# A change to a kernel

A Trainium2 kernel in Tile for eight cores. Each change is traced through the code before it is run; then its result is given, and at the end why.

## The inputs

From the reference program:

~~~python
D_MODEL = 1024
BATCH = 1
SEQ = 1024
DEPTH = 2
A_HEADS = 8
A_HEAD_DIM = 64
A_WIDTH = A_HEADS * A_HEAD_DIM
IDX_HEADS = 8
IDX_DIM = 64
TOPK_MAX = 256
Q_BLOCK = 128
REL_BUCKETS = 32
REL_MAX_DIST = 128
B_HEADS = 4
B_KEY_DIM = 64
B_VAL_DIM = 128
B_KEY_WIDTH = B_HEADS * B_KEY_DIM
B_VAL_WIDTH = B_HEADS * B_VAL_DIM
GATE_RANK = 16
GATE_NORMALIZER = 16.0
GLA_CHUNK = 64
LRU_WIDTH = D_MODEL
LRU_BLOCKS = 4
LRU_BLOCK_DIM = LRU_WIDTH // LRU_BLOCKS
CONV_WIDTH = 4
LRU_C = 8.0
EPS = 1e-6
N_EVEN = (DEPTH + 1) // 2
N_ODD = DEPTH // 2
EVEN_SPLIT_SIZES = (
    A_WIDTH, A_WIDTH, A_WIDTH, A_WIDTH,
    IDX_HEADS * IDX_DIM, IDX_DIM, IDX_HEADS,
    B_KEY_WIDTH, B_KEY_WIDTH, B_VAL_WIDTH,
    B_VAL_WIDTH, GATE_RANK,
)
EVEN_IN = sum(EVEN_SPLIT_SIZES)
MIX_WIDTH_EVEN = A_WIDTH + B_VAL_WIDTH
kernel_name = "hybrid_dsa_gla_rglru_sandwich"
_drawn_inputs = setup_float32
def setup_float32(seed: int = 0) -> dict:
    key = jax.random.key(0)
    ks = jax.random.split(key, 20)
    f32 = jnp.float32
    def nrm(k, shape, scale):
        return jax.random.normal(k, shape, f32) * scale
    u = jax.random.uniform(ks[16], (N_ODD, LRU_WIDTH), f32, 0.9, 0.999)
    a0 = u ** (1.0 / LRU_C)
    return {
        'x': nrm(ks[0], (BATCH, SEQ, D_MODEL), 1.0),
        'rel_bias': nrm(ks[1], (REL_BUCKETS, A_HEADS), 0.2),
        'pre_norm': 1.0 + nrm(ks[2], (DEPTH, D_MODEL), 0.05),
        'post_norm': 1.0 + nrm(ks[3], (DEPTH, D_MODEL), 0.05),
        'even_w_in': nrm(ks[4], (N_EVEN, D_MODEL, EVEN_IN), D_MODEL ** -0.5),
        'even_gate_w2': nrm(ks[5], (N_EVEN, GATE_RANK, B_KEY_WIDTH), GATE_RANK ** -0.5),
        'even_gate_b2': nrm(ks[6], (N_EVEN, B_KEY_WIDTH), 0.1),
        'even_w_out': nrm(ks[7], (N_EVEN, MIX_WIDTH_EVEN, D_MODEL), MIX_WIDTH_EVEN ** -0.5),
        'odd_w_in': nrm(ks[8], (N_ODD, D_MODEL, 2 * LRU_WIDTH), D_MODEL ** -0.5),
        'odd_conv_w': nrm(ks[9], (N_ODD, CONV_WIDTH, LRU_WIDTH), CONV_WIDTH ** -0.5),
        'odd_conv_b': nrm(ks[10], (N_ODD, LRU_WIDTH), 0.02),
        'odd_w_a': nrm(ks[11], (N_ODD, LRU_BLOCKS, LRU_BLOCK_DIM, LRU_BLOCK_DIM), LRU_BLOCK_DIM ** -0.5),
        'odd_b_a': nrm(ks[12], (N_ODD, LRU_WIDTH), 0.02),
        'odd_w_x': nrm(ks[13], (N_ODD, LRU_BLOCKS, LRU_BLOCK_DIM, LRU_BLOCK_DIM), LRU_BLOCK_DIM ** -0.5),
        'odd_b_x': nrm(ks[14], (N_ODD, LRU_WIDTH), 0.02),
        'odd_lambda': jnp.log(a0) - jnp.log1p(-a0),
        'odd_w_out': nrm(ks[15], (N_ODD, LRU_WIDTH, D_MODEL), LRU_WIDTH ** -0.5),
    }
def setup_float32(seed=0):
    import zlib
    import numpy as np
    out = dict(_drawn_inputs(seed))
    spreads = {}
    factors = {'rel_bias': 3.087, 'odd_b_a': 22.387, 'odd_b_x': 8.0}
    for name, (base, spread) in spreads.items():
        noise = np.random.default_rng([zlib.crc32(name.encode()), seed]).standard_normal(out[name].shape)
        drawn = base * np.exp(spread * noise) if base else spread * noise
        out[name] = __import__('jax').numpy.asarray(drawn.astype(out[name].dtype))
    for name, factor in factors.items():
        out[name] = (out[name] * factor).astype(out[name].dtype)
    return out
def setup_inputs():
    return {k: jnp.asarray(v).astype(jnp.bfloat16) for k, v in setup_float32(0).items()}
~~~

## The kernel

This version passes the check below. Parts that the changes do not touch are left out, as marked.

~~~python
import contextlib
import math
import numpy as np
import ml_dtypes
import concourse.bass as bass
from concourse import mybir
dt = mybir.dt
A = mybir.AluOpType
F = mybir.ActivationFunctionType
X = mybir.AxisListType.X
BF, FP = dt.bfloat16, dt.float32
GROUPS = [list(range(8))]
NEG = -1.0e30
TOPK = 256.0
N_BISECT = 11
# ... lines 16 to 18 left out
def _bucket(n):
    n = np.maximum(n, 0)
    nf = np.maximum(n, 1).astype(np.float32)
    large = 16 + (np.log(nf / np.float32(16)) / np.float32(math.log(8.0)) * np.float32(16)).astype(np.int32)
    return np.where(n < 16, n, np.minimum(large, 31))
def _consts():
    bf = ml_dtypes.bfloat16
    p = np.arange(128)
# ... lines 27 to 40 stand in the diff
    b = _bucket(d)
    for i in range(384):
        if d[i] >= 0:
# ... lines 44 to 57 stand in the diff
    pid_pool = nc.gpsimd.partition_id()
    pid_dve = nc.vector.partition_id()
    x_d = ins["x"]
    w_in = ins["even_w_in"]
    ET = mybir.EngineType
    es = contextlib.ExitStack()
    with es:
# ... lines 65 to 70 left out
        def T(shape, dtype, name, **k):
            return P.tile(shape, dtype, name=name, **k)
        def L(shape, dtype, name, **k):
            return stage[0].tile(shape, dtype, name=name, **k)
        es0 = contextlib.ExitStack()
        stage[0] = es0.enter_context(tc.sbuf_pool(name="layer0", bufs=1))
        def big(name):
            return PS.tile([128, 1024], FP, name=name, tag="big", bufs=2)
        def sm(name, shape=(128, 512), dtype=FP):
            return PS.tile(list(shape), dtype, name=name, tag="sm", bufs=4)
        def after(load, inst):
            tc.add_manual_dep(load.ins, inst.ins.name,
                              mybir.DependencyInfo(mybir.DependencyClass.Sync, mybir.DependencyReason.DATA), reason="load order")
        def behind(inst, first):
            tc.add_manual_dep(inst.ins, first.ins.name,
                              mybir.DependencyInfo(mybir.DependencyClass.NoSync, mybir.DependencyReason.DATA), reason="issue order")
        def load(dst, src):
            return nc.sync.dma_start(out=dst, in_=src)
        def wsl(lo, hi):
            return w_in[0, :, lo:hi].rearrange("(k p) f -> p k f", p=128)
        x = T([128, 1024], BF, "x")
        load(x[:], x_d[0, :, :])
        ident = T([128, 128], BF, "ident")
        load(ident[:], ident_d[:, :])
        prm = T([56, 128], BF, "prm")
        load(prm[0:16, :], ins["pre_norm"][:, :].rearrange("l (k p) -> (l k) p", p=128))
        w_ik = L([128, 8, 72], BF, "w_ik")
        load(w_ik[:], wsl(2560, 2632))
        w_lr = L([128, 8, 16], BF, "w_lr")
        load(w_lr[:], wsl(4168, 4184))
# ... lines 101 to 118 stand in the diff
        nc.gpsimd.memset(ones1[:], 1.0)
# ... lines 120 to 125 stand in the diff
        nc.vector.memset(wt[:], 0.0)
        def warm(n, size=128):
            pw = sm("pw")
            for _ in range(n):
                nc.tensor.matmul(pw[:, 0:size], lhsT=wt[:, 0:128], rhs=wt[:, 0:size], start=True, stop=True)
        ident32 = T([128, 128], FP, "ident32")
        nc.gpsimd.tensor_copy(ident32[:], ident[:])
# ... lines 133 to 141 left out
        def rstd_of(ss, n, name):
# ... lines 143 to 145 left out
            last_pow[0] = nc.gpsimd.tensor_tensor(out=r[:], in0=v[:], in1=mhalf[:].to_broadcast(list(ss.shape)), op=A.pow)
            return r
        def rstd2(src, name, scale=1.0):
            sa = T([128, 2], FP, name + "s")
            nc.scalar.activation(junk[:, 0:512], src[:, 0:512], F.Square, scale=scale / 32.0, accum_out=sa[:, 0:1])
            nc.vector.tensor_tensor_reduce(out=junk[:, 512:1024], in0=src[:, 512:1024], in1=src[:, 512:1024], scale=scale * scale / 1024.0, scalar=0.0,
                                           op0=A.mult, op1=A.add, accum_out=sa[:, 1:2])
            v = T([128, 1], FP, name + "v")
            rr = T([128, 1], FP, name + "r")
# ... lines 155 to 169 stand in the diff
            return dst
        streams = iter(range(100))
        def allgather(dst, src):
            with tc.high_priority(), tc.collective(replica_groups=GROUPS, shared_outs=[dst], sems=1, stream=next(streams)) as cc:
                (r,) = cc.sems
                inc = cc.remote_dma_broadcast_einops(dst, src, remote_sem=r, repeat="R p f -> S p R f")
                cc.wait_inc(r, inc, acquire=[dst])
        r0 = rstd2(x, "r0")
        pow0 = last_pow[0]
# ... lines 179 to 181 left out
        npre = T([128, 2, 8], FP, "npre")
        nc.vector.tensor_copy(npre[:].rearrange("p a b -> p (a b)"), pprm[:])
        xT = transposed(x, npre[:, 0, :], "xT")
# ... lines 185 to 211 left out
        iw = T([128, 8], FP, "iw")
        nc.vector.tensor_copy(iw[:], pik[:, 64:72])
        xn0 = T([128, 1024], BF, "xn")
        nc.vector.tensor_scalar(out=xn0[:], in0=x[:], scalar1=r0[:], scalar2=None, op0=A.mult)
        warm(4)
# ... lines 217 to 219 left out
        nc.scalar.activation(sp[:], pgl[:], F.Softplus, scale=-1.0)
        lam_sp = T([128, 8], FP, "lam_sp")
        nc.scalar.activation(lam_sp[:], prmT[:, 16:24], F.Softplus, scale=-1.0)
# ... lines 223 to 284 stand in the diff
                h = 2 * h2 + par
                pil = sm("pil")
                nc.tensor.matmul(pil[:], lhsT=iqT[:, par, h2, :], rhs=ikT[:, hf * 4:hf * 4 + 4, :], start=True, stop=True)
                rl = W2.tile([128, 512], BF, name="rl", tag="rl", bufs=4)
                rls[hf, h] = rl
                if par == 0:
                    nc.scalar.activation(rl[:], pil[:], F.Relu)
                else:
# ... lines 293 to 360 stand in the diff
        pGc = sm("pGc", (128, 2, 256))
        nc.tensor.matmul(pGc[:, 0, :], lhsT=usb[:, 0:128], rhs=sp[:], start=True, stop=True)
        nc.tensor.matmul(pGc[:, 1, :], lhsT=usb[:, 128:256], rhs=sp[:], start=True, stop=True)
        eq = L([128, 256], FP, "eq")
        ek = L([128, 256], FP, "ek")
# ... lines 366 to 372 stand in the diff
        U_own = L([128, 130], FP, "U_own")
        nc.scalar.copy(U_own[:, 128:130], pgt[:, :, 0])
        gmid = T([128, 2], FP, "gmid")
        nc.scalar.copy(gmid[:], pgt[:, :, 1])
        pq = sm("pq", (128, 4, 128))
        def q_chunk(c):
            for k in range(8):
                nc.tensor.matmul(pq[:, c, :], lhsT=WQ[:, k, c * 128:(c + 1) * 128], rhs=xnT[:, k, :], start=(k == 0), stop=(k == 7))
# ... lines 381 to 385 left out
        ev_qT = nc.scalar.copy(qT[:], pq[:])
        pv = sm("pv", (128, 8, 64))
        for k in range(8):
            nc.tensor.matmul(pv[:], lhsT=xnT[:, k, :], rhs=WK[:, k, 512:1024], start=(k == 0), stop=(k == 7))
        nc.scalar.copy(v1v[:, :, 0:64], pv[:])
        VG = L([128, 8, 520], BF, "VG")
        allgather(VG[:], v_own[:])
# ... lines 393 to 399 stand in the diff
        def e_block(j):
            pl = big("pl")
            for par in range(2):
                for h2 in range(4):
                    b0 = par * 64
                    nc.tensor.matmul(pl[:, par * 512 + h2 * 128:par * 512 + (h2 + 1) * 128], lhsT=KG[b0:b0 + 64, j, h2 * 128:(h2 + 1) * 128],
                                     rhs=qT[b0:b0 + 64, h2, :], start=True, stop=True)
            for par in range(2):
                ev = nc.scalar.activation(E[par][:, 1 + j].rearrange("p a b -> p (a b)"), pl[:, par * 512:(par + 1) * 512], F.Exp, scale=0.125)
# ... lines 409 to 411 left out
        ld_ag = load(w_ag[:], wsl(1536, 2048))
        after(ld_ag, ev_e0)
        e_block(1)
        pqk = sm("pqk")
        for k in range(8):
            nc.tensor.matmul(pqk[:], lhsT=xnT[:, k, :], rhs=w_b[:, k, 0:512], start=(k == 0), stop=(k == 7))
# ... lines 418 to 424 stand in the diff
        for k in range(8):
# ... lines 426 to 437 stand in the diff
            nc.tensor.matmul(pU[r0_:r0_ + 64, h // 2, :], lhsT=kt[:, h * 64:(h + 1) * 64], rhs=bv[:, h * 128:(h + 1) * 128],
                             start=True, stop=True)
        nc.scalar.copy(U_own[:, 0:128].bitcast(BF), pU[:].rearrange("p a b -> p (a b)"))
        UG = L([128, 8, 130], FP, "UG")
        allgather(UG[:], U_own[:])
# ... lines 443 to 448 left out
        w_bg = L([128, 8, 512], BF, "w_bg")
        ld_bg = load(w_bg[:], wsl(3656, 4168))
# ... lines 451 to 464 stand in the diff
                nc.tensor.matmul(pg[:], lhsT=xnT[:, k, :], rhs=wt[:, k, :], start=(k == 0), stop=(k == 7))
            return pg
        def gate_act(pg, name):
            th = L([128, 512], BF, "th" + name)
            nc.scalar.activation(th[:], pg[:], F.Tanh, scale=0.5)
            return th
        def gate_mul(pg, th, name):
# ... lines 472 to 492 stand in the diff
            pA = sm("pA", (128, 2, 128))
            b0 = par * 64
            for g in range(2):
                nc.tensor.matmul(pA[:, g, :], lhsT=qkT[b0:b0 + 64, 2 + g, :], rhs=qkT[b0:b0 + 64, g, :], start=True, stop=True)
# ... lines 497 to 502 stand in the diff
        cum = T([128, 2, 8], FP, "cum")
        for p2 in range(2):
# ... lines 505 to 510 stand in the diff
        pavs = [sm("pav0", (128, 4, 65)), sm("pav1", (128, 4, 65))]
        rsum = T([128, 8], FP, "rsum")
        def gated(h):
            nc.vector.scalar_tensor_tensor(out=mixin[:, h * 64:(h + 1) * 64], in0=pavs[h % 2][:, h // 2, 0:64], scalar=rsum[:, h:h + 1],
                                           in1=sag[:, h * 64:(h + 1) * 64], op0=A.mult, op1=A.mult)
        def attend(h):
            par, h2 = h % 2, h // 2
# ... lines 518 to 523 left out
        def in_range(par):
            o1 = T([128, 4], FP, f"o1{par}")
            o2 = T([128, 4], FP, f"o2{par}")
            nc.vector.tensor_scalar(out=o1[:], in0=pavs[par][:, :, 64], scalar1=1e-15, scalar2=None, op0=A.is_ge)
            nc.vector.tensor_scalar(out=o2[:], in0=pavs[par][:, :, 64], scalar1=1e30, scalar2=None, op0=A.is_le)
            nc.vector.tensor_tensor_reduce(out=o2[:], in0=o1[:], in1=o2[:], scale=1.0, scalar=0.0, op0=A.mult, op1=A.add, accum_out=okc[:, par:par + 1])
        attend(0)
# ... lines 531 to 542 stand in the diff
        pgb = gate_mm(w_bg, "b")
        thb = gate_act(pgb, "b")
        attend(3)
        pS = sm("pS", (128, 2, 128))
        for j in range(7):
            nc.tensor.matmul(pS[:], lhsT=ident[:], rhs=US[:, j], start=(j == 0), stop=(j == 6))
        Sb = L([128, 4, 128], BF, "Sb")
        behind(nc.gpsimd.memset(Sb[:], 0.0), pow0)
        nc.scalar.copy(Sb[0:64, 0::2, :], pS[0:64])
        nc.scalar.copy(Sb[64:128, 1::2, :], pS[64:128])
        attend(5)
        po = sm("po", (128, 4, 128))
        for h in range(4):
# ... lines 556 to 562 stand in the diff
        in_range(0)
# ... lines 564 to 578 stand in the diff
            for q in range(4):
# ... lines 580 to 593 stand in the diff
        lg = ea[:, 0:2304].bitcast(FP)
        trf = ea[:, 2304:4352].rearrange("p (h t) -> p h t", h=8)
        Pf = eb[:, 0:1024]
        PfT = eb[:, 1024:2048].rearrange("p (c q) -> p c q", c=8)
# ... lines 598 to 600 left out
        for grp in range(2):
            with tc.If(unsafe > 0):
                if grp == 0:
                    load(trf, raw_band)
                    nc.vector.memset(lg[:, 0:128], 0.0)
                    nc.vector.tensor_scalar(out=msk, in0=sel[:], scalar1=-1.0, scalar2=-NEG, op0=A.add, op1=A.mult)
                for h in range(grp * 4, grp * 4 + 4):
                    b0, h2 = (h % 2) * 64, h // 2
                    plf = big("plf")
                    for hf in range(2):
                        nc.tensor.matmul(plf[:, hf * 512:(hf + 1) * 512], lhsT=qT[b0:b0 + 64, h2, :],
                                         rhs=KG[b0:b0 + 64, hf * 4:hf * 4 + 4, h2 * 128:(h2 + 1) * 128], start=True, stop=True)
                    nc.scalar.activation(lg[:, 128:1152], plf[:], F.Copy, scale=0.125)
                    win = lg[:, bass.ds(pid_dve * 128, 256)]
                    nc.vector.tensor_tensor(out=win, in0=win, in1=trf[:, h, ::-1], op=A.add)
                    nc.vector.tensor_tensor(out=lg[:, 128:1152], in0=lg[:, 128:1152], in1=msk, op=A.add)
                    nc.vector.tensor_reduce(out=mx[:], in_=lg[:, 128:1152], axis=X, op=A.max)
                    nc.vector.tensor_scalar(out=mx[:], in0=mx[:], scalar1=-1.0, scalar2=None, op0=A.mult)
                    nc.scalar.activation(Pf, lg[:, 128:1152], F.Exp, bias=mx[:])
                    for hf in range(2):
                        ptf = sm("ptf", (128, 4, 128), BF)
                        for c in range(4):
                            nc.tensor.transpose(ptf[:, c, :], Pf[:, (hf * 4 + c) * 128:(hf * 4 + c + 1) * 128], ident[:])
                        nc.scalar.copy(PfT[:, hf * 4:hf * 4 + 4], ptf[:])
                    pvf = sm("pvf", (128, 65))
                    for c in range(8):
                        nc.tensor.matmul(pvf[:], lhsT=PfT[:, c, :], rhs=VG[:, c, h * 65:(h + 1) * 65], start=(c == 0), stop=(c == 7))
                    nc.vector.reciprocal(rs[:], pvf[:, 64:65])
                    nc.vector.scalar_tensor_tensor(out=mixin[:, h * 64:(h + 1) * 64], in0=pvf[:, 0:64], scalar=rs[:],
# ... lines 630 to 641 stand in the diff
        brow = L([1, 3, 1024], BF, "brow")
        for i, n in enumerate(["odd_conv_b", "odd_b_a", "odd_b_x"]):
            load(brow[0:1, i, :], ins[n][0:1, :])
        w_ax = L([128, 2, 8, 256], BF, "w_ax")
        load(w_ax[:, 0], ins["odd_w_a"][0].rearrange("n (k p) e -> p (n k) e", p=128))
        load(w_ax[:, 1], ins["odd_w_x"][0].rearrange("n (k p) e -> p (n k) e", p=128))
        w_oo = L([128, 8, 1024], BF, "w_oo")
        load(w_oo[:], ins["odd_w_out"][0].rearrange("(k p) f -> p k f", p=128))
        np1 = L([128, 1024], BF, "npost1")
        load(np1[:], ins["post_norm"][1:2, :].partition_broadcast(128))
        H2 = [slice(0, 512), slice(512, 1024)]
        def sumsq2(srcs, name, scale=1.0):
            sa = T([128, 2], FP, name + "s")
            for i, one in enumerate(srcs):
                nc.scalar.activation(junk[:, H2[i]], one, F.Square, scale=scale / 32.0, accum_out=sa[:, i:i + 1])
            v = T([128, 1], FP, name + "v")
            rr = T([128, 1], FP, name + "r")
# ... lines 659 to 669 stand in the diff
        hT = T([128, 8, 128], BF, "hT1", tag="hT1")
        for hf in range(2):
            pt = sm("pthT1", (128, 4, 128), BF)
            for q in range(4):
                k = hf * 4 + q
                nc.tensor.transpose(pt[:, q, :], x1b[:, k * 128:(k + 1) * 128], ident[:])
            nc.vector.tensor_tensor(out=hT[:, hf * 4:hf * 4 + 4, :], in0=pt[:],
                                    in1=npre[:, 1, hf * 4:hf * 4 + 4].unsqueeze(2).to_broadcast([128, 4, 128]), op=A.mult)
# ... lines 678 to 695 left out
        for hf in range(2):
# ... lines 697 to 703 left out
        for hf in range(2):
# ... lines 705 to 724 left out
        for hf in range(2):
# ... lines 726 to 738 left out
        for hf in range(2):
# ... lines 740 to 751 left out
        for hf in range(2):
            sl = slice(hf * 4, hf * 4 + 4)
# ... lines 754 to 769 left out
        for hf in range(2):
            sl = slice(hf * 4, hf * 4 + 4)
# ... lines 772 to 805 left out
        for hf in range(2):
# ... lines 807 to 813 left out
~~~

## The check

Each version is built for the chip and then run in the instruction-level simulator with its race detector on. The run must end, and the outputs must be finite and agree with the reference within bounds. A version can fail by a data race, a semaphore race, a deadlock, NaN or inf, wrong values, a read of memory that it has not written, or a refusal by the build. The simulator fills memory that was never written with NaN and refuses most reads of bytes that still belong to an earlier tile. Tile gives a tile its slot at its first write; tiles of one tag take their slots in the order in which the code first writes them, while other ready work may be reordered; a deadlock over slots is found when the kernel is built.

## Change 1, to the kernel above

~~~diff
--- before.py
+++ after.py
@@ -27,14 +27,6 @@
     j = np.arange(2048)
     cmask = np.where(j[None, :] - 1024 <= p[:, None], 0.0, BIGNEG).astype(bf)
     ident = np.eye(128, dtype=np.float32).astype(bf)
-    tp, t = p[:, None], p[None, :]
-    le = (tp <= t).astype(np.float32)
-    mid = (tp <= 63).astype(np.float32) * np.ones((1, 128), np.float32)
-    u = np.zeros((128, 258), np.float32)
-    u[:, 0:128] = -(le - mid) / 16.0
-    u[:, 128:256] = -(tp > t).astype(np.float32) / 16.0
-    u[:, 256] = -1.0 / 16.0
-    u[:, 257] = -(p <= 63).astype(np.float32) / 16.0
     jj = np.arange(384)
     d = jj - 127
     oneh = np.zeros((32, 384), np.float32)
@@ -44,14 +36,13 @@
             oneh[b[i], i] += 1.0
             oneh[31, i] -= 1.0
     pm = (np.arange(8)[None, :] < np.arange(8)[:, None]).astype(np.float32)
-    return cmask, ident, u, oneh.astype(bf), pm
+    return cmask, ident, oneh.astype(bf), pm
 def kernel(tc, ins, outs):
     nc = tc.nc
     out = outs[0]
-    cmask_np, ident_np, u_np, oneh_np, pm_np = _consts()
+    cmask_np, ident_np, oneh_np, pm_np = _consts()
     cmask_d = nc.inline_tensor(cmask_np, name="c_cmask")
     ident_d = nc.inline_tensor(ident_np, name="c_ident")
-    u_d = nc.inline_tensor(u_np, name="c_u")
     oneh_d = nc.inline_tensor(oneh_np, name="c_oneh")
     pm_d = nc.inline_tensor(pm_np, name="c_pm")
     pid_sp = nc.sync.partition_id()
@@ -101,18 +92,16 @@
         w2 = L([17, 256], BF, "w2")
         load(w2[0:16, :], ins["even_gate_w2"][0, :, :])
         load(w2[16:17, :], ins["even_gate_b2"][0:1, :])
+        relb = L([32, 8], BF, "relb")
+        load(relb[:], ins["rel_bias"][:, :])
+        oneh = L([32, 384], BF, "oneh")
+        load(oneh[:], oneh_d[:, :])
         load(prm[16:24, :], ins["odd_lambda"][0, :].rearrange("(k p) -> k p", p=128))
         load(prm[24:56, :], ins["odd_conv_w"][0].rearrange("j (k p) -> (j k) p", p=128))
         WQ = T([128, 8, 1024], BF, "WQ", tag="WQ")
         load(WQ[:, :, 512:1024], wsl(2048, 2560))
-        usb = L([128, 258], FP, "usb")
-        load(usb[:], u_d[:, :])
         pm = T([128, 8], FP, "pm")
         load(pm[:], pm_d[bass.ds(pid_sp, 1), :].partition_broadcast(128))
-        relb = L([32, 8], BF, "relb")
-        load(relb[:], ins["rel_bias"][:, :])
-        oneh = L([32, 384], BF, "oneh")
-        load(oneh[:], oneh_d[:, :])
         cmask = L([128, 1024], BF, "cmask", tag="cm")
         load(cmask[:], cmask_d[:, bass.ds(1024 - pid_sp * 128, 1024)])
         ones1 = T([1, 128], BF, "ones1")
@@ -120,6 +109,12 @@
         mhalf = T([128, 1], FP, "mhalf")
         nc.gpsimd.memset(mhalf[:], -0.5)
         junk = T([128, 1024], BF, "junk")
+        usb = L([128, 258], FP, "usb")
+        nc.gpsimd.memset(usb[:], -1.0 / 16.0)
+        nc.gpsimd.affine_select(out=usb[:, 128:256], in_=usb[:, 128:256], compare_op=A.is_ge, fill=0.0, base=-1, pattern=[[-1, 128]], channel_multiplier=1)
+        nc.gpsimd.affine_select(out=usb[:, 257:258], in_=usb[:, 257:258], compare_op=A.is_ge, fill=0.0, base=63, pattern=[[0, 1]], channel_multiplier=-1)
+        nc.gpsimd.affine_select(out=usb[:, 0:128], in_=usb[:, 0:128], compare_op=A.is_ge, fill=0.0, base=0, pattern=[[1, 128]], channel_multiplier=-1)
+        nc.gpsimd.tensor_scalar(out=usb[:, 0:128], in0=usb[:, 0:128], scalar1=usb[:, 257:258], scalar2=None, op0=A.subtract)
         onec = T([128, 1], FP, "onec")
         nc.gpsimd.memset(onec[:], 1.0)
         wt = T([128, 512], BF, "wt")
@@ -155,15 +150,16 @@
             nc.gpsimd.tensor_scalar(out=v[:], in0=sa[:, 0:1], scalar1=sa[:, 1:2], scalar2=1e-6, op0=A.add, op1=A.add)
             last_pow[0] = nc.gpsimd.tensor_tensor(out=rr[:], in0=v[:], in1=mhalf[:], op=A.pow)
             return rr
-        def transposed(src, wcol, name):
+        def transposed(src, wcol, name, act=True):
             dst = T([128, 8, 128], BF, name, tag=name)
             for hf in range(2):
                 pt = sm("pt" + name, (128, 4, 128), BF)
                 for q in range(4):
                     k = hf * 4 + q
                     nc.tensor.transpose(pt[:, q, :], src[:, k * 128:(k + 1) * 128], ident[:])
-                if hf == 0:
-                    nc.vector.tensor_tensor(out=dst[:, 0:4, :], in0=pt[:], in1=wcol[:, 0:4].unsqueeze(2).to_broadcast([128, 4, 128]), op=A.mult)
+                if hf == 0 or not act:
+                    sl = slice(hf * 4, hf * 4 + 4)
+                    nc.vector.tensor_tensor(out=dst[:, sl, :], in0=pt[:], in1=wcol[:, sl].unsqueeze(2).to_broadcast([128, 4, 128]), op=A.mult)
                 else:
                     for q in range(4):
                         nc.scalar.activation(dst[:, 4 + q, :], pt[:, q, :], F.Copy, scale=wcol[:, 4 + q:5 + q])
@@ -223,62 +219,73 @@
         lam4 = T([128, 8], FP, "lam4")
         nc.gpsimd.tensor_scalar(out=lam4[:], in0=lam_sp[:], scalar1=-4.0, scalar2=None, op0=A.mult)
         dg = L([128, 8, 128], BF, "dg", tag="dg")
-        dg0 = nc.vector.tensor_scalar(out=dg[:, 0, :], in0=ident[:], scalar1=iw[:, 0:1], scalar2=None, op0=A.mult)
-        xnT = transposed(xn0, npre[:, 0, :], "hT")
-        warm(14)
-        piq = sm("piq", (128, 4, 128))
-        for c in range(4):
-            for k in range(8):
-                nc.tensor.matmul(piq[:, c, :], lhsT=WQ[:, k, 512 + c * 128:512 + (c + 1) * 128], rhs=xT[:, k, :], start=(k == 0), stop=(k == 7))
-        for h in range(1, 8):
-            nc.vector.tensor_scalar(out=dg[:, h, :], in0=ident[:], scalar1=iw[:, h:h + 1], scalar2=None, op0=A.mult)
-        rbj = T([32, 8], FP, "rbj")
-        rbok = T([32, 1], FP, "rbok")
-        nc.vector.tensor_tensor(out=rbj[:], in0=relb[:], in1=relb[:], op=A.mult)
-        nc.vector.tensor_scalar(out=rbj[:], in0=rbj[:], scalar1=100.0, scalar2=0.0, op0=A.is_le, op1=A.add, accum_out=rbok[:])
-        iqT = L([128, 2, 4, 128], BF, "iqT")
-        behind(nc.gpsimd.memset(iqT[64:128, 0], 0.0), pow0)
-        behind(nc.gpsimd.memset(iqT[0:64, 1], 0.0), pow0)
-        nc.scalar.copy(iqT[0:64, 0], piq[0:64])
-        nc.vector.tensor_copy(iqT[64:128, 1], piq[64:128])
+        for h in range(8):
+            dg0 = nc.gpsimd.tensor_scalar(out=dg[:, h, :], in0=ident[:], scalar1=iw[:, h:h + 1], scalar2=None, op0=A.mult)
         pG = sm("pG", (8, 384))
         nc.tensor.matmul(pG[:], lhsT=relb[:], rhs=oneh[:], start=True, stop=True)
         Graw = L([8, 384], BF, "Graw")
         nc.vector.tensor_copy(Graw[:], pG[:])
         Gexp = L([8, 384], BF, "Gexp")
         nc.scalar.activation(Gexp[:], Graw[:, ::-1], F.Exp)
+        xnT = transposed(xn0, npre[:, 0, :], "hT", False)
+        warm(10)
+        iqT = L([128, 2, 4, 128], BF, "iqT")
+        behind(nc.gpsimd.memset(iqT[64:128, 0], 0.0), pow0)
+        behind(nc.gpsimd.memset(iqT[0:64, 1], 0.0), pow0)
+        for cp in range(2):
+            piq = sm("piq", (128, 2, 128))
+            sl = slice(cp * 2, cp * 2 + 2)
+            for c in range(2):
+                c0 = 512 + (cp * 2 + c) * 128
+                for k in range(8):
+                    nc.tensor.matmul(piq[:, c, :], lhsT=WQ[:, k, c0:c0 + 128], rhs=xT[:, k, :], start=(k == 0), stop=(k == 7))
+            if cp == 0:
+                nc.vector.tensor_copy(iqT[0:64, 0, sl], piq[0:64])
+                nc.vector.tensor_copy(iqT[64:128, 1, sl], piq[64:128])
+            else:
+                nc.scalar.copy(iqT[0:64, 0, sl], piq[0:64])
+                nc.scalar.copy(iqT[64:128, 1, sl], piq[64:128])
+        rbj = T([32, 8], FP, "rbj")
+        rbok = T([32, 1], FP, "rbok")
+        nc.vector.tensor_tensor(out=rbj[:], in0=relb[:], in1=relb[:], op=A.mult)
+        nc.vector.tensor_scalar(out=rbj[:], in0=rbj[:], scalar1=100.0, scalar2=0.0, op0=A.is_le, op1=A.add, accum_out=rbok[:])
         cd = T([128, 32, 128], BF, "cd")
         for j in range(4):
             for g in range(2):
                 i0 = j * 8 + g * 4
                 cdi = nc.gpsimd.tensor_tensor(out=cd[:, i0:i0 + 4, :], in0=ident[:].unsqueeze(1).to_broadcast([128, 4, 128]),
                                         in1=prmT[:, 24 + i0:28 + i0].unsqueeze(2).to_broadcast([128, 4, 128]), op=A.mult)
+                if i0 == 0:
+                    behind(cdi, dg0)
         WK = T([128, 8, 1024], BF, "WK", tag="WK")
         ld_k = load(WK[:, :, 0:512], wsl(512, 1024))
         after(ld_k, dg0)
-        load(WQ[:, :, 0:512], wsl(0, 512))
         Ge = DR.tile([8, 384], BF, name="Ge")
         load(Ge[:], Gexp[:])
         Gd = DR.tile([8, 384], BF, name="Gd")
         load(Gd[:], Graw[:])
+        load(WQ[:, :, 0:512], wsl(0, 512))
         load(WK[:, :, 512:1024], wsl(1024, 1536))
         Tb = L([128, 8, 256], BF, "Tb")
         load(Tb[:], bass.AP(tensor=Ge[:].tensor, offset=Ge[:].offset + 1, ap=[[1, 128], [384, 8], [1, 256]]))
         Tb = Tb[:].rearrange("p h (b t) -> p b h t", b=2)
         raw_band = bass.AP(tensor=Gd[:].tensor, offset=Gd[:].offset, ap=[[1, 128], [384, 8], [1, 256]])
-        warm(10)
-        psc = big("psc")
+        warm(6)
+        psc = [big("psc0"), big("psc1")]
         rls = {}
         def acc(h, hf):
-            nc.tensor.matmul(psc[:, hf * 512:(hf + 1) * 512], lhsT=dg[:, h, :], rhs=rls[hf, h][:],
-                             start=(h == 0), stop=(h == 7))
+            nc.tensor.matmul(psc[hf][:, 0:512], lhsT=dg[:, h, :], rhs=rls[hf, h][:], start=(h == 0), stop=(h == 7))
+        def mask(hf):
+            nc.tensor.matmul(psc[hf][:, 0:512], lhsT=ident[:], rhs=cmask[:, hf * 512:(hf + 1) * 512], start=False, stop=True, skip_group_check=True)
         amax2 = T([128, 2], FP, "amax2")
         def accs(u):
             hf, h2 = u
             acc(2 * h2, hf)
             acc(2 * h2 + 1, hf)
             if h2 == 3:
-                nc.vector.tensor_reduce(out=amax2[:, hf:hf + 1], in_=psc[:, hf * 512:(hf + 1) * 512], axis=X, op=A.max, apply_absolute_value=True)
+                nc.vector.tensor_reduce(out=amax2[:, hf:hf + 1], in_=psc[hf][:, 0:512], axis=X, op=A.max, apply_absolute_value=True)
+            if h2 == 3 and hf == 0:
+                nc.vector.tensor_scalar(out=amax2[:, 0:1], in0=amax2[:, 0:1], scalar1=1e-12, scalar2=None, op0=A.max)
         units = [(hf, h2) for hf in range(2) for h2 in range(4)]
         for n, (hf, h2) in enumerate(units):
             for par in range(2):
@@ -293,68 +300,84 @@
                     nc.vector.tensor_scalar(out=rl[:], in0=pil[:], scalar1=0.0, scalar2=None, op0=A.max)
             if n:
                 accs(units[n - 1])
+            if n == 6:
+                mask(0)
         accs(units[-1])
         rn = T([128, 1], FP, "rn")
-        nc.vector.tensor_scalar(out=rn[:], in0=amax2[:, 0:1], scalar1=amax2[:, 1:2], scalar2=1e-12, op0=A.max, op1=A.max)
+        nc.vector.tensor_scalar(out=rn[:], in0=amax2[:, 0:1], scalar1=amax2[:, 1:2], scalar2=1.0 / 0.49, op0=A.max, op1=A.mult)
         nc.vector.reciprocal(rn[:], rn[:])
-        nc.vector.tensor_scalar(out=rn[:], in0=rn[:], scalar1=0.49, scalar2=None, op0=A.mult)
         s32 = L([128, 1024], FP, "s32")
         sbf = L([128, 1024], BF, "sbf")
-        for hf in range(2):
-            sl = slice(hf * 512, (hf + 1) * 512)
-            nc.tensor.matmul(psc[:, sl], lhsT=ident[:], rhs=cmask[:, sl], start=False, stop=True, skip_group_check=True)
-        nc.scalar.activation(sbf[:], psc[:], F.Copy, scale=rn[:])
         k_own = L([128, 512], BF, "k_own")
         pk = sm("pk", (128, 4, 128))
-        for c in range(4):
+        def k_chunk(c):
             for k in range(8):
                 nc.tensor.matmul(pk[:, c, :], lhsT=WK[:, k, c * 128:(c + 1) * 128], rhs=xnT[:, k, :], start=(k == 0), stop=(k == 7))
+        k_chunk(0)
+        mask(1)
+        for c in range(1, 4):
+            k_chunk(c)
+        nc.scalar.activation(sbf[:, 0:512], psc[0][:, 0:512], F.Copy, scale=rn[:])
+        nc.vector.tensor_scalar(out=sbf[:, 512:1024], in0=psc[1][:, 0:512], scalar1=rn[:], scalar2=None, op0=A.mult)
         ev_k = nc.scalar.copy(k_own[:], pk[:].rearrange("p a b -> p (a b)"))
-        nc.scalar.activation(s32[:], psc[:], F.Copy, scale=rn[:])
+        for hf in range(2):
+            nc.scalar.activation(s32[:, hf * 512:(hf + 1) * 512], psc[hf][:, 0:512], F.Copy, scale=rn[:], bias=0.5)
         KG = L([128, 8, 512], BF, "KG")
         allgather(KG[:], k_own[:])
-        thr = T([128, 1], FP, "thr0")
-        nc.vector.memset(thr[:], 0.0)
-        gcnt = T([128, 1], FP, "gcnt")
+        thrs = [T([128, 1], FP, f"thr{i}") for i in range(N_BISECT + 1)]
+        nc.vector.memset(thrs[0][:], 0.0)
+        gcnt = T([128, N_BISECT], FP, "gcnt")
         junk2 = L([128, 1024], BF, "junk2", tag="ikT")
-        for i in range(N_BISECT):
-            dl = 2.0 ** -(i + 2)
-            tlo = T([128, 1], FP, f"tlo{i}")
-            thi = T([128, 1], FP, f"thi{i}")
-            tl_ = nc.gpsimd.tensor_scalar(out=tlo[:], in0=thr[:], scalar1=-dl, scalar2=None, op0=A.add)
-            if i == 0:
-                behind(tl_, pow0)
-            nc.gpsimd.tensor_scalar(out=thi[:], in0=thr[:], scalar1=dl, scalar2=None, op0=A.add)
-            nc.vector.tensor_scalar(out=junk2[:], in0=sbf[:], scalar1=thr[:], scalar2=0.5 - TOPK, op0=A.is_ge, op1=A.add, accum_out=gcnt[:])
-            thr = T([128, 1], FP, f"thr{i + 1}")
-            nc.vector.tensor_scalar(out=thr[:], in0=gcnt[:], scalar1=tlo[:], scalar2=thi[:], op0=A.max, op1=A.min)
-        hw = 2.0 ** -(N_BISECT + 1)
-        hi = T([128, 1], FP, "hi")
-        lo = T([128, 1], FP, "lo")
-        cnt = T([128, 1], FP, "cnt")
-        nc.vector.tensor_scalar(out=hi[:], in0=thr[:], scalar1=hw, scalar2=None, op0=A.add)
-        nc.gpsimd.tensor_scalar(out=lo[:], in0=thr[:], scalar1=-hw, scalar2=None, op0=A.add)
-        nc.vector.tensor_scalar(out=junk2[:], in0=sbf[:], scalar1=hi[:], scalar2=0.0, op0=A.is_ge, op1=A.add, accum_out=cnt[:])
-        cand = L([128, 1024], FP, "cand")
-        nc.vector.scalar_tensor_tensor(out=cand[:], in0=junk2[:], scalar=NEG, in1=s32[:], op0=A.mult, op1=A.add)
+        turns = iter(range(N_BISECT))
+        def bisect(n, first=None):
+            for _ in range(n):
+                i = next(turns)
+                dl = 2.0 ** -(i + 2)
+                tlo = T([128, 1], FP, f"tlo{i}")
+                thi = T([128, 1], FP, f"thi{i}")
+                tl_ = nc.gpsimd.tensor_scalar(out=tlo[:], in0=thrs[i][:], scalar1=-dl, scalar2=None, op0=A.add)
+                if i == 0:
+                    behind(tl_, pow0)
+                if first is not None:
+                    behind(tl_, first)
+                th_ = nc.gpsimd.tensor_scalar(out=thi[:], in0=thrs[i][:], scalar1=dl, scalar2=None, op0=A.add)
+                nc.vector.tensor_scalar(out=junk2[:], in0=sbf[:], scalar1=thrs[i][:], scalar2=0.5 - TOPK, op0=A.is_ge, op1=A.add, accum_out=gcnt[:, i:i + 1])
+                nc.vector.tensor_scalar(out=thrs[i + 1][:], in0=gcnt[:, i:i + 1], scalar1=tlo[:], scalar2=thi[:], op0=A.max, op1=A.min)
+            return th_
+        def select():
+            thr = thrs[N_BISECT]
+            hw = 2.0 ** -(N_BISECT + 1)
+            hi = T([128, 1], FP, "hi")
+            lo = T([128, 1], FP, "lo")
+            nc.vector.tensor_scalar(out=hi[:], in0=thr[:], scalar1=hw, scalar2=None, op0=A.add)
+            n1 = T([128, N_BISECT], FP, "n1")
+            nc.gpsimd.tensor_scalar(out=n1[:], in0=gcnt[:], scalar1=0.0, scalar2=-1.0e6, op0=A.is_ge, op1=A.mult)
+            nc.gpsimd.tensor_tensor(out=n1[:], in0=n1[:], in1=gcnt[:], op=A.add)
+            nc.gpsimd.tensor_scalar(out=lo[:], in0=thr[:], scalar1=0.5 - hw, scalar2=None, op0=A.add)
+            cand = L([128, 1024], FP, "cand")
+            nc.vector.scalar_tensor_tensor(out=cand[:], in0=sbf[:], scalar=hi[:], in1=s32[:], op0=A.is_lt, op1=A.mult)
+            cn = T([128, 1], FP, "cn")
+            nc.vector.tensor_reduce(out=cn[:], in_=n1[:], axis=X, op=A.max)
+            kk = T([128, 1], FP, "kk")
+            nc.gpsimd.tensor_scalar(out=kk[:], in0=cn[:], scalar1=-1.0, scalar2=0.5, op0=A.mult, op1=A.add)
+            g8 = T([128, 1], FP, "g8")
+            nc.gpsimd.tensor_scalar(out=g8[:], in0=kk[:], scalar1=8.5, scalar2=NEG, op0=A.is_gt, op1=A.mult)
+            eqk = T([128, 8], FP, "eqk")
+            nc.gpsimd.tensor_scalar(out=eqk[:], in0=iot[:], scalar1=kk[:], scalar2=None, op0=A.is_equal)
+            m8 = T([128, 8], FP, "m8")
+            nc.vector.max(m8[:], cand[:])
+            t32 = T([128, 1], FP, "t32")
+            nc.vector.tensor_tensor(out=m8[:], in0=m8[:], in1=eqk[:], op=A.mult)
+            nc.vector.tensor_reduce(out=t32[:], in_=m8[:], axis=X, op=A.add)
+            nc.vector.tensor_scalar(out=t32[:], in0=t32[:], scalar1=g8[:], scalar2=lo[:], op0=A.add, op1=A.max)
+            sel = L([128, 1024], BF, "sel", tag="cm")
+            for hf in range(2):
+                sl = slice(hf * 512, (hf + 1) * 512)
+                nc.vector.tensor_scalar(out=sel[:, sl], in0=s32[:, sl], scalar1=t32[:], scalar2=None, op0=A.is_ge)
+            return sel
         iot = T([128, 8], FP, "iot")
         nc.gpsimd.iota(iot[:], pattern=[[1, 8]], base=1, channel_multiplier=0, allow_small_or_imprecise_dtypes=True)
-        kk = T([128, 1], FP, "kk")
-        nc.gpsimd.tensor_scalar(out=kk[:], in0=cnt[:], scalar1=-1.0, scalar2=TOPK, op0=A.mult, op1=A.add)
-        g8 = T([128, 1], FP, "g8")
-        nc.gpsimd.tensor_scalar(out=g8[:], in0=kk[:], scalar1=8.5, scalar2=NEG, op0=A.is_gt, op1=A.mult)
-        eqk = T([128, 8], FP, "eqk")
-        nc.gpsimd.tensor_scalar(out=eqk[:], in0=iot[:], scalar1=kk[:], scalar2=None, op0=A.is_equal)
-        m8 = T([128, 8], FP, "m8")
-        nc.vector.max(m8[:], cand[:])
-        t32 = T([128, 1], FP, "t32")
-        nc.vector.tensor_tensor(out=m8[:], in0=m8[:], in1=eqk[:], op=A.mult)
-        nc.vector.tensor_reduce(out=t32[:], in_=m8[:], axis=X, op=A.add)
-        nc.vector.tensor_scalar(out=t32[:], in0=t32[:], scalar1=g8[:], scalar2=lo[:], op0=A.add, op1=A.max)
-        sel = L([128, 1024], BF, "sel", tag="cm")
-        for hf in range(2):
-            sl = slice(hf * 512, (hf + 1) * 512)
-            nc.vector.tensor_scalar(out=sel[:, sl], in0=s32[:, sl], scalar1=t32[:], scalar2=None, op0=A.is_ge)
+        bisect(9)
         v_own = L([128, 520], BF, "v_own")
         v1v = v_own[:].rearrange("p (h e) -> p h e", e=65)
         behind(nc.gpsimd.memset(v1v[:, :, 64:65], 2.0), pow0)
@@ -366,7 +389,7 @@
         et = L([128, 256], FP, "et")
         nc.scalar.activation(et[:], pGc[:, 1, :], F.Exp)
         nc.scalar.activation(eq[:], pGc[:, 0, :], F.Exp)
-        nc.scalar.activation(ek[:], pGc[:, 0, :], F.Exp, scale=-1.0)
+        ev_ek = nc.scalar.activation(ek[:], pGc[:, 0, :], F.Exp, scale=-1.0)
         pgt = sm("pgt", (128, 2, 2))
         for p2 in range(2):
             nc.tensor.matmul(pgt[:, p2, :], lhsT=sp[:, p2 * 128:(p2 + 1) * 128], rhs=usb[:, 256:258], start=True, stop=True)
@@ -393,7 +416,7 @@
         w_b = L([128, 8, 1024], BF, "w_b", tag="WB")
         load(w_b[:, :, 0:512], wsl(2632, 3144))
         ld_bv = load(w_b[:, :, 512:1024], wsl(3144, 3656))
-        after(ld_bv, ev_qT)
+        after(ld_bv, ev_ek)
         E = [L([128, 9, 4, 128], BF, "Ea"), L([128, 9, 4, 128], BF, "Eb")]
         for one in E:
             behind(nc.gpsimd.memset(one[:, 0], 0.0), pow0)
@@ -418,7 +441,15 @@
         qk = L([128, 512], FP, "qk", tag="qk")
         nc.scalar.copy(qk[:], pqk[:])
         kt = L([128, 256], BF, "kt")
-        nc.gpsimd.tensor_tensor(out=kt[:], in0=qk[:, 256:512], in1=et[:], op=A.mult)
+        kt_ = nc.gpsimd.tensor_tensor(out=kt[:], in0=qk[:, 256:512], in1=et[:], op=A.mult)
+        qd = L([128, 256], BF, "qd")
+        kd = L([128, 256], BF, "kd")
+        bis9 = bisect(1, kt_)
+        qd_ = nc.gpsimd.tensor_tensor(out=qd[:], in0=qk[:, 0:256], in1=eq[:], op=A.mult)
+        behind(qd_, bis9)
+        bis10 = bisect(1, qd_)
+        behind(nc.gpsimd.tensor_tensor(out=kd[:], in0=qk[:, 256:512], in1=ek[:], op=A.mult), bis10)
+        sel = select()
         e_block(2)
         e_block(3)
         pbv = sm("pbv")
@@ -426,12 +457,14 @@
             nc.tensor.matmul(pbv[:], lhsT=xnT[:, k, :], rhs=w_b[:, k, 512:1024], start=(k == 0), stop=(k == 7))
         bv = L([128, 512], BF, "bv")
         nc.scalar.copy(bv[:], pbv[:])
-        qd = L([128, 256], BF, "qd")
-        kd = L([128, 256], BF, "kd")
-        nc.gpsimd.tensor_tensor(out=qd[:], in0=qk[:, 0:256], in1=eq[:], op=A.mult)
-        nc.gpsimd.tensor_tensor(out=kd[:], in0=qk[:, 256:512], in1=ek[:], op=A.mult)
         e_block(4)
         e_block(5)
+        pqd = sm("pqd", (128, 4, 128), BF)
+        for c in range(2):
+            nc.tensor.transpose(pqd[:, c, :], qd[:, c * 128:(c + 1) * 128], ident[:])
+            nc.tensor.transpose(pqd[:, 2 + c, :], kd[:, c * 128:(c + 1) * 128], ident[:])
+        qkT = L([128, 4, 128], BF, "qkT")
+        nc.scalar.copy(qkT[:], pqd[:])
         pU = sm("pU", (128, 2, 128))
         for h in range(4):
             r0_ = (h % 2) * 64
@@ -451,14 +484,18 @@
         after(ld_bg, ev_e6)
         w_o = L([128, 8, 1024], BF, "w_o", tag="WB")
         wo_src = ins["even_w_out"][0].rearrange("(k p) f -> p k f", p=128)
+        load(w_o[:, 0:4], wo_src[:, 0:4])
         load(w_o[:, 4:8], wo_src[:, 4:8])
-        load(w_o[:, 0:4], wo_src[:, 0:4])
         np0 = T([128, 1024], BF, "npost0")
         load(np0[:], ins["post_norm"][0:1, :].partition_broadcast(128))
         w_xr = T([128, 8, 1024], BF, "w_xr", tag="WQ")
-        load(w_xr[:], ins["odd_w_in"][0, :, 0:1024].rearrange("(k p) f -> p k f", p=128))
+        def odd_half(dst, hf, lo_):
+            load(dst[:, :, hf * 512:(hf + 1) * 512], ins["odd_w_in"][0, :, lo_ + hf * 512:lo_ + (hf + 1) * 512].rearrange("(k p) f -> p k f", p=128))
+        for hf in range(2):
+            odd_half(w_xr, hf, 0)
         w_g = T([128, 8, 1024], BF, "w_g", tag="WK")
-        load(w_g[:], ins["odd_w_in"][0, :, 1024:2048].rearrange("(k p) f -> p k f", p=128))
+        for hf in range(2):
+            odd_half(w_g, hf, 1024)
         def gate_mm(wt, name):
             pg = sm("pg" + name)
             for k in range(8):
@@ -472,21 +509,6 @@
             s = L([128, 512], FP, "sg" + name)
             nc.vector.scalar_tensor_tensor(out=s[:], in0=th[:], scalar=1.0, in1=pg[:], op0=A.add, op1=A.mult)
             return s
-        pqd = sm("pqd", (128, 4, 128), BF)
-        for c in range(2):
-            nc.tensor.transpose(pqd[:, c, :], qd[:, c * 128:(c + 1) * 128], ident[:])
-            nc.tensor.transpose(pqd[:, 2 + c, :], kd[:, c * 128:(c + 1) * 128], ident[:])
-        qkT = L([128, 4, 128], BF, "qkT")
-        nc.scalar.copy(qkT[:], pqd[:])
-        selT = L([128, 8, 128], BF, "selT", tag="dg")
-        for hf in range(2):
-            pselT = sm("pselT", (128, 4, 128), BF)
-            for c in range(4):
-                nc.tensor.transpose(pselT[:, c, :], sel[:, (hf * 4 + c) * 128:(hf * 4 + c + 1) * 128], ident[:])
-            if hf == 0:
-                nc.scalar.copy(selT[:, 0:4], pselT[:])
-            else:
-                nc.vector.tensor_copy(selT[:, 4:8], pselT[:])
         pga = gate_mm(w_ag, "a")
         AT0 = L([128, 4, 128], BF, "AT0")
         for par in range(2):
@@ -497,6 +519,15 @@
             nc.scalar.copy(AT0[:, par::2, :], pA[:])
         AT = L([128, 4, 128], BF, "AT")
         nc.gpsimd.affine_select(out=AT[:], in_=AT0[:], compare_op=A.is_ge, fill=0.0, base=0, pattern=[[0, 4], [1, 128]], channel_multiplier=-1)
+        selT = L([128, 8, 128], BF, "selT", tag="dg")
+        for hf in range(2):
+            pselT = sm("pselT", (128, 4, 128), BF)
+            for c in range(4):
+                nc.tensor.transpose(pselT[:, c, :], sel[:, (hf * 4 + c) * 128:(hf * 4 + c + 1) * 128], ident[:])
+            if hf == 0:
+                nc.scalar.copy(selT[:, 0:4], pselT[:])
+            else:
+                nc.vector.tensor_copy(selT[:, 4:8], pselT[:])
         mixin = L([128, 1024], BF, "mixin")
         gm = T([128, 2, 8], FP, "gm")
         nc.vector.tensor_tensor(out=gm[:], in0=UG[:, :, 128:130].rearrange("p j a -> p a j"), in1=pm[:].unsqueeze(1).to_broadcast([128, 2, 8]), op=A.mult)
@@ -505,6 +536,7 @@
             nc.vector.tensor_tensor_scan(out=cum[:, p2, :], data0=onec[:].to_broadcast([128, 8]), data1=gm[:, p2, :], initial=0.0, op0=A.mult, op1=A.add)
         tot = T([128, 2], FP, "tot")
         nc.vector.tensor_tensor(out=tot[:], in0=cum[:, :, 7], in1=gmid[:], op=A.add)
+        tha = gate_act(pga, "a")
         wE = T([128, 2, 8], FP, "wE")
         for p2 in range(2):
             nc.scalar.activation(wE[:, p2, :], cum[:, p2, :], F.Exp, scale=-1.0, bias=tot[:, p2:p2 + 1])
@@ -531,12 +563,13 @@
         wS = T([128, 7, 2], FP, "wS")
         nc.vector.tensor_tensor(out=wS[:].rearrange("p j a -> p a j"), in0=wE[:, :, 0:7], in1=pm[:, 0:7].unsqueeze(1).to_broadcast([128, 2, 7]), op=A.mult)
         US = L([128, 7, 2, 128], BF, "US")
-        for j in range(7):
+        nc.gpsimd.tensor_tensor(out=US[:, 0:4], in0=UG[:, 0:4, 0:128].bitcast(BF).rearrange("p j (a v) -> p j a v", a=2),
+                                in1=wS[:, 0:4].unsqueeze(3).to_broadcast([128, 4, 2, 128]), op=A.mult)
+        for j in range(4, 7):
             for p2 in range(2):
                 nc.scalar.activation(US[:, j, p2, :], UG[:, j, p2 * 64:(p2 + 1) * 64].bitcast(BF), F.Copy, scale=wS[:, j, p2:p2 + 1])
         for h in (2, 4, 6):
             attend(h)
-        tha = gate_act(pga, "a")
         attend(1)
         sag = gate_mul(pga, tha, "a")
         nc.vector.reciprocal(rsum[:, 0::2], pavs[0][:, :, 64])
@@ -556,7 +589,6 @@
             nc.tensor.matmul(po[:, h, :], lhsT=AT[:, h, :], rhs=bv[:, h * 128:(h + 1) * 128], start=True, stop=False)
             nc.tensor.matmul(po[:, h, :], lhsT=qkT[:, h // 2, :], rhs=Sb[:, h, :], start=False, stop=True)
         attend(7)
-        sbg = gate_mul(pgb, thb, "b")
         ssh = T([128, 4], FP, "ssh")
         for h in range(4):
             nc.scalar.activation(junk[:, 0:128], po[:, h, :], F.Square, scale=2.0 / 128.0 ** 0.5, accum_out=ssh[:, h:h + 1])
@@ -564,15 +596,13 @@
         for h in (0, 2, 4, 6):
             gated(h)
         nc.vector.reciprocal(rsum[:, 1::2], pavs[1][:, :, 64])
+        in_range(1)
         for h in (1, 3, 5, 7):
             gated(h)
-        in_range(1)
+        sbg = gate_mul(pgb, thb, "b")
+        nc.vector.tensor_scalar(out=ssh[:], in0=ssh[:], scalar1=256e-6, scalar2=None, op0=A.add)
         rh = T([128, 4], FP, "rh")
-        nc.vector.tensor_scalar(out=ssh[:], in0=ssh[:], scalar1=256e-6, scalar2=None, op0=A.add)
         nc.gpsimd.tensor_tensor(out=rh[:], in0=ssh[:], in1=mhalf[:].to_broadcast([128, 4]), op=A.pow)
-        for h in range(4):
-            hs = slice(512 + h * 128, 512 + (h + 1) * 128)
-            nc.vector.scalar_tensor_tensor(out=mixin[:, hs], in0=po[:, h, :], scalar=rh[:, h:h + 1], in1=sbg[:, h * 128:(h + 1) * 128], op0=A.mult, op1=A.mult)
         mT = T([128, 8, 128], BF, "mT", tag="xT")
         def mixin_T(half):
             pta = sm("pta", (128, 4, 128), BF)
@@ -580,14 +610,13 @@
                 k = half * 4 + q
                 nc.tensor.transpose(pta[:, q, :], mixin[:, k * 128:(k + 1) * 128], ident[:])
             nc.scalar.copy(mT[:, half * 4:half * 4 + 4, :], pta[:])
-        mixin_T(0)
         pok = sm("pok", (1, 1))
         nc.tensor.matmul(pok[:], lhsT=okc[:, 0:1], rhs=onec[:], start=True, stop=False)
         nc.tensor.matmul(pok[:], lhsT=okc[:, 1:2], rhs=onec[:], start=False, stop=False)
         nc.tensor.matmul(pok[:], lhsT=rbok[:], rhs=onec[0:32, :], start=False, stop=True)
+        mixin_T(0)
         flag = T([1, 1], dt.int32, "flag")
         nc.vector.tensor_scalar(out=flag[:], in0=pok[:], scalar1=1279.5, scalar2=None, op0=A.is_lt)
-        mixin_T(1)
         unsafe = nc.values_load(flag[0:1, 0:1], engines=[ET.PE, ET.DVE, ET.Activation, ET.SP], min_val=0, max_val=1)
         ea = E[0][:].rearrange("p a b c -> p (a b c)")
         eb = E[1][:].rearrange("p a b c -> p (a b c)")
@@ -630,12 +659,17 @@
                                                    in1=sag[:, h * 64:(h + 1) * 64], op0=A.mult, op1=A.mult)
                 if grp == 1:
                     mixin_T(0)
-        pm01 = [sm("pmix0"), sm("pmix1")]
+        for h in range(4):
+            hs = slice(512 + h * 128, 512 + (h + 1) * 128)
+            nc.vector.scalar_tensor_tensor(out=mixin[:, hs], in0=po[:, h, :], scalar=rh[:, h:h + 1], in1=sbg[:, h * 128:(h + 1) * 128], op0=A.mult, op1=A.mult)
+        pm01 = [big("pmix0"), big("pmix1")]
         warm(4)
-        for order, last in (((0, 1, 2, 3), False), ((4, 5, 6, 7), True)):
+        for order in ((0, 1, 2, 3), (4, 5, 6, 7)):
+            if order[0]:
+                mixin_T(1)
             for hf in range(2):
                 for k in order:
-                    nc.tensor.matmul(pm01[hf][:], lhsT=mT[:, k, :], rhs=w_o[:, k, hf * 512:(hf + 1) * 512],
+                    nc.tensor.matmul(pm01[hf][:, 0:512], lhsT=mT[:, k, :], rhs=w_o[:, k, hf * 512:(hf + 1) * 512],
                                      start=(k == 0), stop=(k == 7))
         es0.close()
         stage[0] = es.enter_context(tc.sbuf_pool(name="layer1", bufs=1, reuse_waits="tile"))
@@ -659,11 +693,11 @@
             nc.gpsimd.tensor_scalar(out=v[:], in0=sa[:, 0:1], scalar1=sa[:, 1:2], scalar2=1e-6, op0=A.add, op1=A.add)
             nc.gpsimd.tensor_tensor(out=rr[:], in0=v[:], in1=mhalf[:], op=A.pow)
             return rr
-        rp0 = sumsq2([pm01[0][:], pm01[1][:]], "rp0")
+        rp0 = sumsq2([pm01[0][:, 0:512], pm01[1][:, 0:512]], "rp0")
         pn = L([128, 1024], FP, "pn", tag="pn")
         x1b = T([128, 1024], BF, "x1b", tag="xn")
         for hf in range(2):
-            nc.vector.tensor_tensor(out=pn[:, H2[hf]], in0=pm01[hf][:], in1=np0[:, H2[hf]], op=A.mult)
+            nc.vector.tensor_tensor(out=pn[:, H2[hf]], in0=pm01[hf][:, 0:512], in1=np0[:, H2[hf]], op=A.mult)
         for hf in range(2):
             nc.vector.scalar_tensor_tensor(out=x1b[:, H2[hf]], in0=pn[:, H2[hf]], scalar=rp0[:], in1=x[:, H2[hf]], op0=A.mult, op1=A.add)
         r1 = sumsq2([x1b[:, H2[0]], x1b[:, H2[1]]], "r1")
~~~

### Trace

1. The hunks, in the diff's order.
   - `usb` is built on GpSimd instead of loaded; `relb` and `oneh` load earlier.
   - `transposed` gains `act`.
   - `dg` moves to GpSimd, `pG` moves up, and `piq` becomes two `sm` tiles.
   - The `Ge`/`Gd` loads precede `WQ[:, :, 0:512]`.
   - `psc` becomes two `big` tiles, with `mask(hf)` and a floor on `amax2`.
   - `s32` gains bias 0.5, bisection is split 9+1+1, and `select` takes its count from `gcnt` history.
   - `ld_bv` now waits on `ev_ek`; `qd`, `kd`, `pqd` and `selT` move.
   - `w_o`, `w_xr` and `w_g` loads are reordered or split.
   - Four `US` rows go to GpSimd; `tha`, `sbg` and `in_range(1)` move.
   - `po` is read after the If, and `pm01` moves to `big`.

2. Does `usb` equal the removed table? The memset gives -1/16 everywhere.
   - Columns 128:256 keep where -1+p-t >= 0, so p > t: the old `tp > t`.
   - Column 257 keeps where 63-p >= 0.
   - Columns 0:128 keep t-p >= 0, and then `op0=A.subtract` with column 257 gives -(le)/16 + mid/16, the old -(le-mid)/16.
   - Column 256 stays -1/16.
   
   At p=0, t=0 the first block gives 0 in both versions; at p=100, t=100 it gives -1/16 in both. Column 257 is selected before it is used as a scalar. All values are exact, and each core reads only its own partitions.

3. `piq`: at cp=0, c0 runs 512, 640; at cp=1, 768, 896, covering the old four chunks. `iqT[0:64, 0, sl]` and `iqT[64:128, 1, sl]` with sl 0:2 and 2:4 fill the data quarters, and the two memsets fill the rest. Every byte of `iqT` has a writer before `pil`.

4. `dg` h=0..7 is written on GpSimd from `ident` and `iw`, both written earlier. `dg0` is now the h=7 instruction, and `after(ld_k, dg0)` still has a producer that needs no `WK`. On the SP queue `Ge` waits for `Gexp`, which needs `pG`, `relb` and `oneh`, loaded before. None of that needs the later `WQ[:, :, 0:512]`, so no cycle forms.

5. PSUM: `big` is 4 KiB, two slots, four banks; `sm` takes four. `psc0` and `psc1` fill both `big` slots. Does `mask(0)` destroy the accumulation or pollute the maximum? At n=4 `accs(units[3])` ends hf 0 and traces the reduce; at n=6 `mask(0)` is traced, so it is a write after that read. Only `h == 0` starts, and each tile has its own bank. The Trainium skill's PSUM page says a matmul without the first flag adds where the written bit is set; the h=0..7 matmuls set every column. `mask(1)` comes after the hf 1 reduce, and `pk`'s start flags are in another bank. The first `pl` waits for the `s32` copies, which need no `pl`.

6. Scale: `amax2[:, 0:1]` is floored at 1e-12, then max(a0, a1)·(1/0.49) is inverted, giving 0.49/max as before. `sbf` halves come from ACT and DVE on different tiles; both write bf16 to SBUF.

7. Can the history replace the removed count at `hi`? A turn down at thr_i gives thr_i - 2^-(i+2); if all later turns go up, the end is thr_i - 2^-12. Thus `hi` = thr_11 + 2^-12 is exactly that probed threshold, dyadic and exact in fp32. It is the lowest threshold with count < 256, so its `gcnt` is the largest negative one. `n1` pushes nonnegative entries to about -1e6, and the maximum is cnt - 255.5, so kk = -cn + 0.5 = 256 - cnt. With no turn down, kk is about 1e6, `g8` is NEG and `t32` is `lo`; the old kk of 256 did the same. Trips: `bisect(9)` uses i=0..8, then 9, then 10; `thrs[11]` and all 11 columns are written before `select`.

8. Does zero in `cand` outrank candidates? Unmasked scores lie in about [-0.49, 0.49], and with bias 0.5 in [0.01, 0.99]; taken entries give 0, below every candidate. For a row with 250 keys, thr ends at -0.5+2^-12, kk=6, the eight maxima are 0, and `lo` = 0. `sel` then admits all 250 and no masked key, whose `s32` is hugely negative. For one valid key kk is 255, `eqk` is zero and `g8` is NEG, so `t32` is `lo`. Masked products in `m8` are no worse than in the old `cand`, which also kept masked `s32` values. `lo` carries the same 0.5 shift.

9. GpSimd order as written: kt, tlo9/thi9, qd, tlo10/thi10, kd. `th_` at 10 waits for DVE's `thrs[10]`, which needs `sbf` and earlier turns only; `kt` needs ACT's `qk`. DVE therefore waits on GpSimd and PE forward only, and `pqd` on PE follows `kd` with nothing in the bisection needing `pqd`. The `behind` edges are all GpSimd on GpSimd and point backward in the trace.

10. `US[:, 0:4]`: the bitcast gives [128, 4, 256] with row step 260, split to a=2, v=128; element (j, a, v) matches the old slice `p2 * 64`. `wS` broadcasts over v. Three free dims fit; all operands are SBUF, legal for GpSimd. Rows 4 to 6 stay on ACT, so all seven are written before `pS`.

11. `sm` slots: at `po` the live ones are `pav0`, `pav1`, `pgb` and `po`, after `pS` is copied. `pok` then needs one. Are its releasers behind it? The `gated` calls, `in_range` and `sbg` all precede `pok` and need no new slot, so slots free up. Across the If only `po` stays live, leaving three for `ptf`, `pvf` and `pta`. `rh` and `sbg` are written before the If; `sbg` is read before `es0.close()`.

12. The tail: `mixin[:, 512:1024]` is written after both If blocks, then `mixin_T(1)` runs when `order[0]` is 4, before k=4..7. `mT` 0:4 was written before or inside the If. `pm01` uses one bank of each `big` tile, with start at k=0 and stop at k=7; `plf` has finished, and later readers use `[:, 0:512]`. Any other layer 1 users of `big` would stand in omitted lines.

13. Loads: `ev_ek` is assigned before `after(ld_bv, ev_ek)`. The `w_xr` and `w_g` halves cover 0:512 and 512:1024 of the same sources. `in_range(1)` reads `pavs[1]` after all odd attends.

14. Forecast: no fault follows from a printed line. The riskiest new read is `cn` in place of a fresh count; it is closed by `hi` being a probed threshold and by `gcnt[:, i:i + 1]` keeping every turn. Remaining doubt sits with immediate `bias=0.5` on a Copy with pointer scale, which the engine's scale-and-bias form permits. The version is expected to pass.

Verdict before the run: it passes the check (chance of passing: 84 in 100).

### Result

The version deadlocked.

~~~text
concourse.bass_interp.DeadlockException: Deadlock detected!
Tile ptf_1096 (needed by I-1083, BassTileConditionalBlock from kernel.py::631) is waiting for a slot of tag 'sm' of pool 'ps' (bufs=4); only 1 of that tag's slots is held (by po_1007), but this control-flow block can't start until as many are free as its body uses.
If the tiles on a line above must be live at the same time, raise bufs= for their tag or give some of them another tag.
Core 0, ins I-1215, BassTileConditionalBlock from kernel.py::631 deadlocked waiting for instruction I-1199, InstMatmult from kernel.py::652 to complete in instruction I-1215
Core 0, ins I-1215, BassTileConditionalBlock from kernel.py::631 deadlocked waiting for instruction I-1111, InstMatmult from kernel.py::656 to complete in instruction I-1215
Core 0, ins I-1215, BassTileConditionalBlock from kernel.py::631 deadlocked waiting for instruction I-1174, InstMatmult from kernel.py::656 to complete in instruction I-1215
Core 0, ins I-1215, BassTileConditionalBlock from kernel.py::631 deadlocked waiting for instruction I-1086, InstTensorScalarPtr from kernel.py::635 to complete in instruction I-1215
Core 0, ins I-1215, BassTileConditionalBlock from kernel.py::631 deadlocked waiting for instruction I-1187, InstTensorTensor from kernel.py::644 to complete in instruction I-1215
Core 0, ins I-1215, BassTileConditionalBlock from kernel.py::631 deadlocked waiting for instruction I-1099, InstMatmult from kernel.py::652 to complete in instruction I-1215
Core 0, ins I-1215, B
~~~

## Trying a fix

The message says that the If block of kernel.py::631 (`ptf_1096`, needed by I-1083) cannot start until as many `sm` slots are free as its body uses, and that `po_1007` holds one of four. Per head the body makes two `ptf` and one `pvf`, twelve tiles for four heads, so it claims all four slots; three are free. The change moved the `mixin[:, hs]` loop, the last reader of `po`, behind both If blocks. The block waits for `po`'s release, and the reader stands behind the block. Step 11 counted three free slots as enough. The printed I-1215 lines, cut at the end, name waits on work inside the block. A repair can end `po` before the first If. Its operands `rh` and `sbg` are ready there, so moving the loop behind `flag` needs no new tile. No other `sm` or `big` tile in printed lines spans the If.

~~~diff
--- before.py
+++ after.py
@@ -618,4 +618,7 @@
         flag = T([1, 1], dt.int32, "flag")
         nc.vector.tensor_scalar(out=flag[:], in0=pok[:], scalar1=1279.5, scalar2=None, op0=A.is_lt)
+        for h in range(4):
+            hs = slice(512 + h * 128, 512 + (h + 1) * 128)
+            nc.vector.scalar_tensor_tensor(out=mixin[:, hs], in0=po[:, h, :], scalar=rh[:, h:h + 1], in1=sbg[:, h * 128:(h + 1) * 128], op0=A.mult, op1=A.mult)
         unsafe = nc.values_load(flag[0:1, 0:1], engines=[ET.PE, ET.DVE, ET.Activation, ET.SP], min_val=0, max_val=1)
         ea = E[0][:].rearrange("p a b c -> p (a b c)")
@@ -660,7 +663,4 @@
                 if grp == 1:
                     mixin_T(0)
-        for h in range(4):
-            hs = slice(512 + h * 128, 512 + (h + 1) * 128)
-            nc.vector.scalar_tensor_tensor(out=mixin[:, hs], in0=po[:, h, :], scalar=rh[:, h:h + 1], in1=sbg[:, h * 128:(h + 1) * 128], op0=A.mult, op1=A.mult)
         pm01 = [big("pmix0"), big("pmix1")]
         warm(4)
~~~

With `po` read before the If, all four `sm` slots can be free at both blocks, and both `big` slots are free too because `pm01` is written only afterwards. `mixin_T(1)` still runs after the blocks and reads columns 512:1024, which the blocks do not write. No space is added. The remaining risk is a second fault that the deadlock hid: values in the new selection, or a user of `big` in left-out layer 1 lines. Chance of passing: 82 in 100.

The patched version passed the check.

The run confirms that ending `po` ahead of the first If removes the deadlock and that no second fault shows in this check; the patched version was not run on a chip. The patch gives up one part of the change, the gated `po` reads placed behind the If blocks. A copy of `po` to SBUF before the first block, multiplied afterwards, is another place to mend, and is untried.

## Why change 1 failed

The deciding rule comes from the message: the block "can't start until as many are free as its body uses". With three of four slots free it was still refused, so its body counts for all four, although its tiles are used in turn. The twelve tiles of the body do not count as twelve: the patched version passes with four slots, so the demand stops at `bufs`. Before change 1 the `mixin[:, hs]` loop read `po` ahead of both Ifs, so `po` held no slot there.

On a chip. The build stops while the instructions are being ordered, so no program exists and nothing reaches a chip.

The trace in hindsight. Step 11 is the false step. It reasoned that "only `po` stays live, leaving three for `ptf`, `pvf` and `pta`" and closed there, as if three free slots were enough. In straight-line code tiles of one tag can take turns in the free slots, but the question was what the block as a whole asks for.

The printed code showed the risk: `bufs=4` in `sm`, three `sm` tiles per head inside the block, and a reader of `po` moved behind it. The If is scheduled as one discrete unit, so its demand had to be compared with the slots free before it starts.

Step 12 traced the same late write of `mixin[:, 512:1024]` and checked only its order against `mixin_T(1)`, not the slot that its input holds. Step 14 then wrongly concluded that no fault follows from a printed line; it named `cn` as the riskiest new read and passed over the one of `po`.

To carry over. When a pool tile that the block does not use stays live across a `tc.If`, for example because its last reader was moved past it, and the block's own tiles of that tag are all made inside it, as here, compare the slots of its tag that the whole block uses, at most `bufs`, with those left free, since the block then starts only when that many are free.
